# A change to a kernel

A Trainium2 kernel in Tile for eight cores. Each change is traced through the code before it is run; then its result is given, and at the end why.

## The inputs

From the reference program:

~~~python
D_MODEL = 1024
BATCH = 1
SEQ = 256
DEPTH = 2
D_MIX = D_MODEL
D_POOL = D_MIX // 2
D_HGRN = D_MIX - D_POOL
POOL_WINDOWS = (2, 4, 8, 16)
N_POOL_GROUPS = len(POOL_WINDOWS)
POOL_GROUP_DIM = D_POOL // N_POOL_GROUPS
HGRN_HEADS = 4
HGRN_HEAD_DIM = D_HGRN // HGRN_HEADS
CHUNK = 64
D_IN = D_POOL + 4 * D_HGRN
D_FF = ((8 * D_MODEL // 3 + 127) // 128) * 128
ALPHA = (2.0 * DEPTH) ** 0.25
BETA = (8.0 * DEPTH) ** -0.25
LN_EPS = 1e-5
RMS_EPS = 1e-6
kernel_name = "macaron_pool_hgrn2_deepnorm_hybrid"
_drawn_inputs = setup_float32
def setup_float32(seed: int = 0) -> dict:
    key = jax.random.key(0)
    ks = jax.random.split(key, 16)
    nrm = jax.random.normal
    f32 = jnp.float32
    x = nrm(ks[0], (BATCH, SEQ, D_MODEL), f32)
    w_in = nrm(ks[1], (DEPTH, D_MODEL, D_IN), f32) * D_MODEL ** -0.5
    pool_w = nrm(ks[2], (DEPTH, N_POOL_GROUPS, POOL_GROUP_DIM, POOL_GROUP_DIM), f32) * POOL_GROUP_DIM ** -0.5
    pool_scale = 1.0 + 0.02 * nrm(ks[3], (DEPTH, D_POOL), f32)
    lb_param = 0.5 * nrm(ks[4], (DEPTH, D_HGRN), f32)
    hgrn_norm_g = 1.0 + 0.02 * nrm(ks[5], (DEPTH, HGRN_HEAD_DIM), f32)
    w_out = nrm(ks[6], (DEPTH, D_MIX, D_MODEL), f32) * (D_MIX ** -0.5 * BETA)
    ffn1_gate = nrm(ks[7], (DEPTH, D_MODEL, D_FF), f32) * D_MODEL ** -0.5
    ffn1_up = nrm(ks[8], (DEPTH, D_MODEL, D_FF), f32) * D_MODEL ** -0.5
    ffn1_down = nrm(ks[9], (DEPTH, D_FF, D_MODEL), f32) * (D_FF ** -0.5 * BETA)
    ffn2_gate = nrm(ks[10], (DEPTH, D_MODEL, D_FF), f32) * D_MODEL ** -0.5
    ffn2_up = nrm(ks[11], (DEPTH, D_MODEL, D_FF), f32) * D_MODEL ** -0.5
    ffn2_down = nrm(ks[12], (DEPTH, D_FF, D_MODEL), f32) * (D_FF ** -0.5 * BETA)
    ln_g = 1.0 + 0.02 * nrm(ks[13], (DEPTH, 3, D_MODEL), f32)
    ln_b = 0.02 * nrm(ks[14], (DEPTH, 3, D_MODEL), f32)
    return {"x": x, "w_in": w_in, "pool_w": pool_w, "pool_scale": pool_scale, "lb_param": lb_param,
            "hgrn_norm_g": hgrn_norm_g, "w_out": w_out, "ffn1_gate": ffn1_gate, "ffn1_up": ffn1_up,
            "ffn1_down": ffn1_down, "ffn2_gate": ffn2_gate, "ffn2_up": ffn2_up, "ffn2_down": ffn2_down,
            "ln_g": ln_g, "ln_b": ln_b}
def setup_float32(seed=0):
    import zlib
    import numpy as np
    out = dict(_drawn_inputs(seed))
    spreads = {}
    factors = {'pool_scale': 8.0, 'hgrn_norm_g': 8.0}
    for name, (base, spread) in spreads.items():
        noise = np.random.default_rng([zlib.crc32(name.encode()), seed]).standard_normal(out[name].shape)
        drawn = base * np.exp(spread * noise) if base else spread * noise
        out[name] = __import__('jax').numpy.asarray(drawn.astype(out[name].dtype))
    for name, factor in factors.items():
        out[name] = (out[name] * factor).astype(out[name].dtype)
    return out
def setup_inputs():
    return {k: jnp.asarray(v).astype(jnp.bfloat16) for k, v in setup_float32(0).items()}
~~~

## The kernel

This version passes the check below.

~~~python
import ml_dtypes
import numpy as np
from concourse import mybir
import concourse.bass as bass
AF = mybir.ActivationFunctionType
ALU = mybir.AluOpType
BF = mybir.dt.bfloat16
F32 = mybir.dt.float32
I32 = mybir.dt.int32
ET = mybir.EngineType
GROUPS = [list(range(8))]
ALPHA = 4.0 ** 0.25
ALPHA_HI = float(np.float32(ALPHA).astype(ml_dtypes.bfloat16))
ALPHA_LO = ALPHA - ALPHA_HI
LN_EPS = 1e-5
RMS_EPS = 1e-6
FCH = [(0, 128), (128, 128), (256, 96)]
NLEV = 6
def input_shard_spec():
    ax = ("core_a", "core_b", "hbm")
    col = (None, None, ax)
    row = (None, ax, None)
    return {
        "ffn1_gate": col, "ffn1_up": col, "ffn1_down": row,
        "ffn2_gate": col, "ffn2_up": col, "ffn2_down": row,
    }
def _const_table():
    eye = np.eye(128, dtype=np.float32)
    s = np.arange(128)
    a = s[:, None] % 32
    b = np.arange(32)[None, :]
    masks = [(a == b)]
    for l in range(1, NLEV):
        m = 2 ** (l - 1)
        masks.append(((a // m) % 2 == 0) & (b // m == a // m + 1))
    msk = np.stack(masks, 1).astype(np.float32).reshape(128, NLEV * 32)
    blk = (s[:, None] // 32 == np.arange(128)[None, :] // 32).astype(np.float32)
    return np.concatenate(
        [eye, 0.5 * eye, ALPHA_HI * eye, ALPHA_LO * eye,
         np.ones((128, 128), np.float32), msk, blk], 1).astype(ml_dtypes.bfloat16)
def _stat_table():
    b = np.kron(np.eye(16), np.ones((8, 8))) / 1024
    eps = np.zeros((128, 2))
    eps[:, 1] = LN_EPS
    return np.concatenate([b, eps], 1).astype(np.float32)
def _pool_table():
    out = np.zeros((4, 128, 3, 128), np.float32)
    for g, w in enumerate((2, 4, 8, 16)):
        m = np.zeros((256, 256), np.float32)
        for t in range(256):
            lo = max(0, t - w + 1)
            m[lo:t + 1, t] = 1.0 / min(t + 1, w)
            m[t, t] -= 1.0
        out[g, :, 0] = m[:128, :128]
        out[g, :, 1] = m[128:, 128:]
        out[g, :, 2] = m[:128, 128:]
    return out.reshape(4 * 128, 3 * 128).astype(ml_dtypes.bfloat16)
def kernel(tc, ins, outs):
    nc = tc.nc
    V, A, P, T = nc.vector, nc.scalar, nc.gpsimd, nc.tensor
    pid = nc.partition_id()
    head = pid // 2
    other = pid + 1 - (pid % 2) * 2
    stab = nc.inline_tensor(_stat_table(), name="stab")
    ctab = nc.inline_tensor(_const_table(), name="ctab")
    ptab = nc.inline_tensor(_pool_table(), name="ptab")
    import contextlib
    st = contextlib.ExitStack()
    with st:
        sb = st.enter_context(tc.sbuf_pool(name="sb", bufs=1))
        wk = st.enter_context(tc.sbuf_pool(name="wk", bufs=1))
        ps = st.enter_context(tc.psum_pool(name="ps", bufs=2))
        ps1 = st.enter_context(tc.psum_pool(name="ps1", bufs=1))
        NC = 128 * 5 + NLEV * 32 + 128
        cst = sb.tile([128, NC], BF, name="cst")
        eye, half_eye = cst[:, 0:128], cst[:, 128:256]
        alpha_hi, alpha_lo = cst[:, 256:384], cst[:, 384:512]
        ones1 = cst[:, 512:640]
        msk = cst[:, 640:640 + NLEV * 32]
        blk = cst[:, 640 + NLEV * 32:NC]
        stt = sb.tile([128, 130], F32, name="stt")
        sumb, epsc = stt[:, 0:128], stt[:, 128:130]
        zero = sb.tile([128, 512], BF, name="zero")
        V.memset(zero[:], 0.0)
        pm = sb.tile([128, 3, 128], BF, name="pm")
        vec = sb.tile([128, 128], BF, name="vec")
        xin = sb.tile([128, 2, 1024], BF, name="xin")
        xv = ins["x"][0].rearrange("(h t) d -> t h d", h=2)
        dummy = sb.tile([128, 8], BF, name="dummy")
        A.activation(dummy[:], zero[:, 0:8], AF.Silu)
        nc.scalar.dma_start(out=cst[:, 0:128], in_=ctab[:, 0:128])
        nc.sync.dma_start(out=xin[:, 0, :], in_=xv[:, 0, :])
        V.memset(vec[:], 0.0)
        W, loads = {}, []
        def ld(cost, out, in_):
            loads.append((cost, out, in_))
        def load_ffn(l, f):
            wg = sb.tile([128, 8, 352], BF, name=f"wg{l}{f}")
            wu = sb.tile([128, 8, 352], BF, name=f"wu{l}{f}")
            wd = sb.tile([128, 3, 1024], BF, name=f"wd{l}{f}")
            g = ins[f"ffn{f}_gate"][l].rearrange("(k p) f -> p k f", p=128)
            u = ins[f"ffn{f}_up"][l].rearrange("(k p) f -> p k f", p=128)
            for k in (0, 4):
                ld(1.1, wg[:, k:k + 4, :], g[:, k:k + 4, :])
            if (l, f) == (0, 1):
                ld(0.8, xin[:, 1, :], xv[:, 1, :])
            for k in (0, 4):
                ld(1.1, wu[:, k:k + 4, :], u[:, k:k + 4, :])
            d = ins[f"ffn{f}_down"][l]
            for k in range(2):
                ld(0.8, wd[:, k, :], d[128 * k:128 * k + 128, :])
            ld(0.6, wd[0:96, 2, :], d[256:352, :])
            W[l, f] = (wg, wu, wd)
        def load_mix(l):
            w = ins["w_in"][l].rearrange("(k p) f -> p k f", p=128)
            wf = sb.tile([128, 8, 128], BF, name=f"wf{l}")
            wq = sb.tile([128, 8, 128], BF, name=f"wq{l}")
            wsg = sb.tile([128, 8, 64], BF, name=f"wsg{l}")
            wvu = sb.tile([128, 8, 256], BF, name=f"wvu{l}")
            wo = sb.tile([128, 1024], BF, name=f"wo{l}")
            pw = sb.tile([128, 64], BF, name=f"pw{l}")
            ld(1.45, wf[:], w[:, :, bass.ds(head * 128 + 1024, 128)])
            ld(1.45, wq[:], w[:, :, bass.ds(head * 128 + 512, 128)])
            ld(0.73, wvu[:, :, 0:64], w[:, :, bass.ds(pid * 64 + 1536, 64)])
            ld(0.73, wvu[:, :, 64:128], w[:, :, bass.ds(other * 64 + 1536, 64)])
            ld(1.45, wvu[:, :, 128:256], w[:, :, bass.ds(head * 128, 128)])
            ld(0.73, wsg[:], w[:, :, bass.ds(pid * 64 + 2048, 64)])
            pwv = ins["pool_w"][l].rearrange("g c d -> (g c) d")
            ld(0.1, pw[:], pwv[bass.ds(head * 128, 128), bass.ds((pid % 2) * 64, 64)])
            if l == 0:
                ld(0.3, pm[:], ptab[:, :].rearrange("(g s) (k t) -> g s k t", g=4, k=3)[bass.ds(head, 1)].squeeze(0))
            ld(0.38, wo[0:64, :], ins["w_out"][l][bass.ds(pid * 64 + 512, 64), :])
            ld(0.38, wo[64:128, :], ins["w_out"][l][bass.ds(pid * 64, 64), :])
            W[l, "m"] = (wf, wq, wsg, wvu, wo, pw)
        def issue(us, dep=None):
            while loads and us > 0:
                cost, out, in_ = loads.pop(0)
                i = nc.sync.dma_start(out=out, in_=in_)
                if dep is not None:
                    tc.add_manual_dep(i.ins, dep.ins.name, mybir.DependencyInfo(
                        mybir.DependencyClass.Sync, mybir.DependencyReason.DATA), reason="pace")
                us -= cost
        load_ffn(0, 1)
        issue(100)
        nc.scalar.dma_start(out=cst[:, 128:NC], in_=ctab[:, 128:NC])
        nc.scalar.dma_start(out=stt[:], in_=stab[:, :])
        nc.scalar.dma_start(out=vec[0:48, :], in_=ins["ln_g"].rearrange("l i (q f) -> (l i q) f", q=8))
        nc.scalar.dma_start(out=vec[48:96, :], in_=ins["ln_b"].rearrange("l i (q f) -> (l i q) f", q=8))
        nc.scalar.dma_start(out=vec[96:98, :], in_=ins["lb_param"][:, bass.ds(head * 128, 128)])
        nc.scalar.dma_start(out=vec[98:100, 0:64], in_=ins["hgrn_norm_g"][:, bass.ds((pid % 2) * 64, 64)])
        nc.scalar.dma_start(out=vec[98:100, 64:128], in_=ins["pool_scale"][:, bass.ds(pid * 64, 64)])
        load_mix(0)
        issue(1.4)
        load_ffn(0, 2)
        load_ffn(1, 1)
        load_mix(1)
        load_ffn(1, 2)
        vecT = sb.tile([128, 128], F32, name="vecT")
        lbt = sb.tile([128, 2], F32, name="lbt")
        lbc = sb.tile([128, 2], F32, name="lbc")
        gtab = {}
        def setup_vec():
            p = ps1.tile([128, 512], F32, tag="z", name="vps")
            T.matmul(p[:, 0:128], vec[:], eye, start=True, stop=True)
            A.copy(vecT[:], p[:, 0:128])
            V.tensor_tensor(lbt[:, 0:1], vecT[:, 97:98], vecT[:, 96:97], op=ALU.subtract)
            A.activation(lbt[:, 1:2], lbt[:, 0:1], AF.Tanh, scale=0.5)
            V.tensor_scalar(lbc[:, 0:1], lbt[:, 1:2], -0.25, 0.25, op0=ALU.mult, op1=ALU.add)
            V.tensor_scalar(lbc[:, 1:2], lbt[:, 1:2], 0.25, 0.75, op0=ALU.mult, op1=ALU.add)
        def setup_tab(cols):
            p = ps1.tile([128, 512], F32, tag="z", name="vps")
            for j, col in enumerate(cols):
                sel = sb.tile([128, 128], BF, name=f"sel{col}")
                P.tensor_copy(sel[:].rearrange("p (t q) -> p t q", q=8), erep(col))
                T.matmul(p[:, 128 * j:128 * j + 128], sel[:], vec[:], start=True, stop=True)
            t = sb.tile([128, len(cols), 128], BF, name=f"gtab{cols[0]}")
            A.copy(t[:].rearrange("p a b -> p (a b)"), p[:, 0:128 * len(cols)])
            for j, col in enumerate(cols):
                gtab[col] = t[:, j, :]
        def erep(col):
            return eye[:, col:col + 8].unsqueeze(1).broadcast_to([128, 16, 8])
        wm = {}
        for h in range(2):
            for i in range(8):
                n = max(64 >> i, 1)
                t = sb.tile([128, n, 4], F32, name=f"wm{h}_{i}")
                V.memset(t[:], 1.0)
                wm[h, i] = t
        sbig = {}
        for h in range(2):
            t = sb.tile([128, 128], BF, name=f"sbig{h}")
            P.memset(t[:], 0.0)
            sbig[h] = t
        xT, xown = {}, {}
        def load_x(h):
            xT[h] = sb.tile([128, 128, 8], BF, name=f"xT0{h}")
            for q4 in range(2):
                p = ps1.tile([128, 512], F32, tag=("z", "mx")[q4], name="xps")
                for j in range(4):
                    q = q4 * 4 + j
                    T.matmul(p[:, j * 128:(j + 1) * 128], xin[:, h, q * 128:(q + 1) * 128], eye, start=True, stop=True)
                for j in range(2):
                    q = q4 * 4 + j * 2
                    dst = xT[h][:, :, q:q + 2].rearrange("p t q -> p q t")
                    src = p[:, j * 256:(j + 1) * 256].rearrange("p (q t) -> p q t", q=2)
                    if q4:
                        V.tensor_copy(dst, src)
                    else:
                        A.copy(dst, src)
            xown[h] = sb.tile([128, 128], BF, name=f"xo0{h}")
            P.tensor_copy(xown[h][:], xT[h][:].rearrange("p t q -> p (t q)")[:, bass.ds(pid * 128, 128)])
        def filler(n):
            p = ps1.tile([128, 512], F32, tag="mx", name="fill")
            for _ in range(n):
                T.matmul(p[:], zero[:, 0:128], zero[:], start=True, stop=True)
        sent = {}
        def send(cc, k, l, i, h, part):
            recv = bufs["rv", l, i, h]
            inc = cc.remote_dma_broadcast_einops(recv[:], part[:], remote_sem=cc.sems[2 * k],
                                                 rearrange="R (S t) (q f) -> S (t q) R f", sizes=dict(S=8, q=8))
            cc.wait_inc(cc.sems[2 * k], inc, acquire=[recv[:]])
        def x1(l, i, h, ident):
            recv = bufs["rv", l, i, h]
            z = ps1.tile([128, 512], F32, tag="z", name="z")
            T.matmul(z[:, 0:128], xown[h][:], alpha_hi, start=True, stop=False)
            T.matmul(z[:, 0:128], xown[h][:], alpha_lo, start=False, stop=False)
            for r in range(8):
                T.matmul(z[:, 0:128], ident, recv[:, r, :], start=False, stop=(r == 7))
            st = wk.tile([128, 2], F32, tag=f"st{h}", name="st")
            jk = wk.tile([128, 128], BF, tag=f"jk{h}", name="jk")
            A.activation(jk[:], z[:, 0:128], AF.Copy, accum_out=st[:, 0:1])
            A.activation(jk[:], z[:, 0:128], AF.Square, accum_out=st[:, 1:2])
            sent[h] = (z, st)
        def x2a(l, i, h):
            z, st = sent[h]
            T.matmul(z[:, 128:130], sumb, st[:], start=True, stop=True)
            mb = wk.tile([128, 2], F32, tag=f"mb{h}", name="mb")
            v = wk.tile([128, 1], F32, tag=f"var{h}", name="var")
            rstd = wk.tile([128, 1], F32, tag=f"rs{h}", name="lnr")
            z3 = wk.tile([128, 128], F32, tag=f"z3{h}", name="z3")
            V.tensor_tensor(mb[:], z[:, 128:130], epsc, op=ALU.add)
            V.scalar_tensor_tensor(v[:], mb[:, 0:1], mb[:, 0:1], mb[:, 1:2], op0=ALU.mult, op1=ALU.subtract, reverse1=True)
            P.tensor_tensor(rstd[:], v[:], mhalf[:], op=ALU.pow)
            col = (l * 3 + i) * 8
            V.scalar_tensor_tensor(z3[:], z[:, 0:128], mb[:, 0:1], gtab[col], op0=ALU.subtract, op1=ALU.mult)
            sent[h] = (z, z3, rstd)
        def x2b(cc, k, l, i, h):
            ag = cc.sems[2 * k + 1]
            s, z3, rstd = sent[h]
            col = 48 + (l * 3 + i) * 8
            xo = sb.tile([128, 128], BF, name=f"xo{l}{i}{h}")
            if l == 1 and i == 2:
                last_op = V.scalar_tensor_tensor(xo[:], z3[:], rstd[:], gtab[col], op0=ALU.mult, op1=ALU.add)
                nat = bufs["ag", l, i, h]
                inc = cc.remote_dma_broadcast_einops(nat[:], xo[:], remote_sem=ag, repeat="R (t q) f -> S (R t) (q f)", sizes=dict(q=8))
                cc.wait_inc(ag, inc, acquire=[nat[:]])
                nc.sync.dma_start(out=outs[0][0, 128 * h:128 * h + 128, :], in_=nat[:])
            else:
                zn = wk.tile([128, 128], BF, tag=f"zn{h}", name="zn")
                V.tensor_scalar(zn[:], z3[:], rstd[:], None, op0=ALU.mult)
                T.matmul(s[:, 256:384], vec[:], erep(col), start=True, stop=False)
                T.matmul(s[:, 256:384], zn[:], eye, start=False, stop=True)
                last_op = V.tensor_copy(xo[:], s[:, 256:384])
                xt = bufs["ag", l, i, h]
                inc = cc.remote_dma_broadcast_einops(xt[:].rearrange("p (r t) q -> p r (t q)", r=8), xo[:], remote_sem=ag,
                                                     repeat="R p f -> S p R f")
                cc.wait_inc(ag, inc, acquire=[xt[:]])
                xT[h], xown[h] = xt, xo
            issue(1.8, last_op)
        def evac(part, c, dn):
            o = part[:, c * 256:(c + 1) * 256]
            return V.tensor_copy(o, dn[:, 0:256]) if c % 2 == 0 else A.copy(o, dn[:, 0:256])
        def ffn(cc, k, l, f, h):
            wg, wu, wd = W[l, f]
            i = 0 if f == 1 else 2
            hT = wk.tile([128, 3, 128], BF, tag=f"hT{h}", name="hT")
            x = xT[h]
            gus = [None] * 3
            def mm(j, a, ks):
                o, n = FCH[j]
                for q in ks:
                    T.matmul(gus[j][0:n, a, :], (wg, wu)[a][:, q, o:o + n], x[:, :, q], start=(q == 0), stop=(q == 7))
            def act(j):
                n = FCH[j][1]
                sg = wk.tile([128, 128], BF, tag=f"sg{h}{j}", name="sg")
                A.activation(sg[0:n, :], gus[j][0:n, 0, :], AF.Silu)
                V.tensor_tensor(hT[0:n, j, :], gus[j][0:n, 1, :], sg[0:n, :], op=ALU.mult)
            first = (l, f) == (0, 1)
            for j in range(3):
                if first and h:
                    gus[j] = ps.tile([128, 2, 128], F32, tag="dn", name="gu", bufs=3)
                else:
                    gus[j] = ps.tile([128, 2, 128], F32, tag="gu", name="gu", bufs=3)
                if not first:
                    mm(j, 0, range(4))
                    yield
                    mm(j, 0, range(4, 8))
                    yield
                    mm(j, 1, range(4))
                    yield
                    mm(j, 1, range(4, 8))
                    act(j)
                    yield
            if first:
                for a in range(2):
                    for ks in (range(0, 4), range(4, 8)):
                        for j in range(3):
                            mm(j, a, ks)
                    yield
                for j in range(3):
                    act(j)
            part = wk.tile([128, 1024], BF, tag=f"part{h}", name="part")
            dns = {}
            def down(c, js):
                if c not in dns:
                    dns[c] = ps.tile([128, 512], F32, tag="dn", name="dn", bufs=3)
                for j in js:
                    n = FCH[j][1]
                    T.matmul(dns[c][:, 0:256], hT[0:n, j, :], wd[0:n, j, c * 256:(c + 1) * 256], start=(j == 0), stop=(j == 2))
                return evac(part, c, dns[c]) if 2 in js else None
            down(0, (0, 1))
            down(1, (0, 1))
            down(0, (2,))
            down(1, (2,))
            if not first:
                yield
            down(2, (0, 1, 2))
            e = down(3, (0, 1, 2))
            send(cc, k, l, i, h, part)
            issue(1.8, e)
            yield
            x1(l, i, h, half_eye)
            yield
            x2a(l, i, h)
            yield
            x2b(cc, k, l, i, h)
            yield
        carry = {}
        def mixer(cc, k, l, h):
            wf, wq, wsg, wvu, wo, pw = W[l, "m"]
            x = xT[h]
            QA = wk.tile([128, 9, 128], BF, tag=f"QA{h}", name="QA")
            KB = wk.tile([128, 9, 128], BF, tag=f"KB{h}", name="KB")
            fp = ps.tile([128, 2, 128], F32, tag="gu", name="fp", bufs=3)
            for q in range(8):
                T.matmul(fp[:, 0, :], wf[:, q, :], x[:, :, q], start=(q == 0), stop=(q == 7))
            for q in range(8):
                T.matmul(fp[:, 1, :], wq[:, q, :], x[:, :, q], start=(q == 0), stop=(q == 7))
            th = wk.tile([128, 128], F32, tag=f"th{h}", name="th")
            A.activation(th[:], fp[:, 0, :], AF.Tanh, scale=0.5)
            fg = wm[h, 0][:, :, 1:3]
            th3 = th[:].rearrange("p (n e) -> p n e", e=2)
            kb3 = KB[:, 0, :]
            if l == 0:
                V.tensor_scalar(fg, th3, 0.5, 0.5, op0=ALU.mult, op1=ALU.add)
                V.tensor_scalar(kb3, th[:], -0.5, 0.5, op0=ALU.mult, op1=ALU.add)
            else:
                kf = wk.tile([128, 128], F32, tag=f"kf{h}", name="kf")
                V.tensor_scalar(fg, th3, lbc[:, 0:1], lbc[:, 1:2], op0=ALU.mult, op1=ALU.add)
                V.tensor_scalar(kf[:], th[:], -1.0, 1.0, op0=ALU.mult, op1=ALU.add)
                V.tensor_tensor(kb3, kf[:], lbc[:, 0:1].to_broadcast([128, 128]), op=ALU.mult)
            A.activation(QA[:, 0, :], fp[:, 1, :], AF.Copy, scale=128.0 ** -0.5)
            V.tensor_tensor(QA[:, 1, :].rearrange("p (n e) -> p n e", e=2), QA[:, 0, :].rearrange("p (n e) -> p n e", e=2), fg, op=ALU.mult)
            P.tensor_copy(KB[:, 1, :], KB[:, 0, :])
            yield
            vp = ps.tile([128, 512], F32, tag="dn", name="vp", bufs=3)
            for q in range(8):
                T.matmul(vp[:, 0:256], x[:, :, q], wvu[:, q, :], start=(q == 0), stop=(q == 7))
            gp = ps.tile([128, 2, 128], F32, tag="gu", name="gp", bufs=3)
            for q in range(8):
                T.matmul(gp[0:64, 0, :], wsg[:, q, :], x[:, :, q], start=(q == 0), stop=(q == 7))
            vu = wk.tile([128, 256], BF, tag=f"vu{h}", name="vu")
            A.copy(vu[:], vp[:, 0:256])
            sg = wk.tile([128, 128], BF, tag=f"sgm{h}", name="sgm")
            A.activation(sg[0:64, :], gp[0:64, 0, :], AF.Silu)
            pp = ps.tile([128, 2, 128], F32, tag="gu", name="pp", bufs=3)
            T.matmul(pp[:, 0, :], vu[:, 128:256], pm[:, h, :], start=True, stop=(h == 0))
            if h == 1:
                T.matmul(pp[:, 0, :], carry["vu"][:, 128:256], pm[:, 2, :], start=False, stop=True)
            pt = wk.tile([128, 128], BF, tag=f"pt{h}", name="pt")
            A.copy(pt[:], pp[:, 0, :])
            T.matmul(pp[64:128, 1, :], pw[:], pt[:], start=True, stop=True)
            yT = wk.tile([128, 128], BF, tag=f"yT{h}", name="yT")
            A.activation(yT[64:128, :], pp[64:128, 1, :], AF.Copy, scale=vecT[64:128, 98 + l:99 + l])
            yield
            for i in range(7):
                m = 1 << i
                w = wm[h, i]
                n = 64 >> i
                if i < 6:
                    wn = wm[h, i + 1]
                    V.tensor_tensor(wn[:, :, 1:3], w[:, :, 1].rearrange("p (n e) -> p n e", e=2),
                                    w[:, :, 2].rearrange("p (n e) -> p n e", e=2), op=ALU.mult)
                lv = i + 1
                sh = [128, n, 2, m]
                def v4(tile, lev):
                    return tile[:, lev, :].rearrange("p (n e m) -> p n e m", e=2, m=m)
                V.tensor_tensor(v4(QA, lv + 1), v4(QA, lv), w[:, :, 0:2].unsqueeze(3).broadcast_to(sh), op=ALU.mult)
                P.tensor_tensor(v4(KB, lv + 1), v4(KB, lv), w[:, :, 2:4].unsqueeze(3).broadcast_to(sh), op=ALU.mult)
            yield
            sp = ps1.tile([128, NLEV, 32], F32, tag="mx", name="sp")
            for lv in range(NLEV):
                for b in range(4):
                    c = slice(32 * b, 32 * b + 32)
                    T.matmul(sp[c, lv, :], KB[:, lv, c], QA[:, lv, c], start=True, stop=True)
            sm = wk.tile([128, NLEV, 32], BF, tag=f"sm{h}", name="sm")
            V.tensor_tensor(sm[:].rearrange("p l t -> p (l t)"), sp[:].rearrange("p l t -> p (l t)"), msk, op=ALU.mult)
            sd = wk.tile([128, 32], F32, tag=f"sd{h}", name="sd")
            V.tensor_reduce(sd[:], sm[:].rearrange("p l t -> p t l"), axis=mybir.AxisListType.X, op=ALU.add)
            sx = wk.tile([128, 128], BF, tag=f"sx{h}", name="sx")
            V.tensor_tensor(sx[:].rearrange("p (a t) -> p a t", a=4), sd[:].unsqueeze(1).broadcast_to([128, 4, 32]),
                            blk.rearrange("p (a t) -> p a t", a=4), op=ALU.mult)
            bp = ps.tile([128, 2, 128], F32, tag="dn", name="bp", bufs=3)
            T.matmul(bp[0:32, 0, 32:64], KB[:, 6, 0:32], QA[:, 6, 32:64], start=True, stop=True)
            T.matmul(bp[64:96, 0, 96:128], KB[:, 6, 64:96], QA[:, 6, 96:128], start=True, stop=True)
            T.matmul(bp[0:64, 0, 64:128], KB[:, 7, 0:64], QA[:, 7, 64:128], start=True, stop=True)
            A.copy(sbig[h][0:32, 32:64], bp[0:32, 0, 32:64])
            A.copy(sbig[h][64:96, 96:128], bp[64:96, 0, 96:128])
            A.copy(sbig[h][0:64, 64:128], bp[0:64, 0, 64:128])
            if h == 1:
                T.matmul(bp[:, 1, :], carry["k"], QA[:, 8, :], start=True, stop=True)
                sc = wk.tile([128, 128], BF, tag="sc", name="sc")
                A.copy(sc[:], bp[:, 1, :])
            yield
            op = ps.tile([128, 2, 128], F32, tag="gu", name="op", bufs=3)
            T.matmul(op[:, 0, :], vu[:, 0:128], sx[:], start=True, stop=False)
            T.matmul(op[:, 0, :], vu[:, 0:128], sbig[h][:], start=False, stop=(h == 0))
            if h == 1:
                T.matmul(op[:, 0, :], carry["vu"][:, 0:128], sc[:], start=False, stop=True)
            if h == 0:
                carry["k"], carry["vu"] = KB[:, 8, :], vu
            o2 = wk.tile([128, 128], BF, tag=f"o2{h}", name="o2")
            A.activation(o2[:], op[:, 0, :], AF.Square)
            og = wk.tile([128, 128], BF, tag=f"og{h}", name="og")
            V.scalar_tensor_tensor(og[0:64, :], op[0:64, 0, :], vecT[0:64, 98 + l:99 + l], sg[0:64, :], op0=ALU.mult, op1=ALU.mult)
            rs = ps1.tile([128, 512], F32, tag="mx", name="rs")
            T.matmul(rs[:, 0:1], o2[:], ones1[:, 0:1], start=True, stop=True)
            yield
            rv = wk.tile([128, 1], F32, tag=f"rvv{h}", name="rvv")
            V.tensor_scalar(rv[:], rs[:, 0:1], 1.0 / 128, RMS_EPS, op0=ALU.mult, op1=ALU.add)
            rstd = wk.tile([128, 1], F32, tag=f"rstd{h}", name="rstd")
            P.tensor_tensor(rstd[:], rv[:], mhalf[:], op=ALU.pow)
            dg = wk.tile([128, 128], BF, tag=f"dg{h}", name="dg")
            V.tensor_tensor(dg[:], eye, rstd[:].to_broadcast([128, 128]), op=ALU.mult)
            T.matmul(rs[0:64, 128:256], ones1[:, 0:64], dg[:], start=True, stop=True)
            V.tensor_tensor(yT[0:64, :], og[0:64, :], rs[0:64, 128:256], op=ALU.mult)
            part = wk.tile([128, 1024], BF, tag=f"part{h}", name="part")
            for c in range(4):
                dn = ps.tile([128, 512], F32, tag="dn", name="dn", bufs=3)
                T.matmul(dn[:, 0:256], yT[:], wo[:, c * 256:(c + 1) * 256], start=True, stop=True)
                e = evac(part, c, dn)
            send(cc, k, l, 1, h, part)
            issue(1.8, e)
            yield
            x1(l, 1, h, eye)
            yield
            x2a(l, 1, h)
            yield
            x2b(cc, k, l, 1, h)
            yield
        bufs = {}
        for l in range(2):
            for i in range(3):
                for h in range(2):
                    bufs["rv", l, i, h] = sb.tile([128, 8, 128], BF, name=f"rv{l}{i}{h}")
                    if (l, i) == (1, 2):
                        bufs["ag", l, i, h] = sb.tile([128, 1024], BF, name=f"nat{h}")
                    else:
                        bufs["ag", l, i, h] = sb.tile([128, 128, 8], BF, name=f"xT{l}{i}{h}")
        mhalf = sb.tile([128, 1], F32, name="mhalf")
        V.memset(mhalf[:], -0.5)
        with tc.collective(replica_groups=GROUPS, sems=24, shared_outs=[b[:] for b in bufs.values()]) as cc, \
                tc.manual_schedule(engines={ET.PE}):
            def go(g, n=1):
                for _ in range(n):
                    next(g)
            def tail(new, old):
                go(new, 9); go(old)
                go(new, 3); go(old)
                go(new); go(old)
                go(new)
            filler(7)
            load_x(0)
            fa, fb = ffn(cc, 0, 0, 1, 0), ffn(cc, 1, 0, 1, 1)
            go(fa)
            load_x(1)
            go(fb)
            go(fa)
            setup_vec()
            setup_tab((0, 8, 16))
            setup_tab((24, 32, 40, 88))
            go(fb)
            go(fa)
            go(fb)
            go(fa, 3)
            for l in range(2):
                if l == 1:
                    fb = ffn(cc, 7, l, 1, 1)
                    tail(fb, fa)
                ma = mixer(cc, 6 * l + 2, l, 0)
                mb = mixer(cc, 6 * l + 3, l, 1)
                go(ma, 2); go(fb)
                go(ma); go(fb, 2)
                go(ma, 2)
                go(mb, 1); go(ma)
                go(mb, 1); go(ma)
                go(mb, 1); go(ma, 2)
                go(mb, 3)
                fa = ffn(cc, 6 * l + 4, l, 2, 0)
                tail(fa, mb)
                fb = ffn(cc, 6 * l + 5, l, 2, 1)
                tail(fb, fa)
                if l == 0:
                    fa = ffn(cc, 6, 1, 1, 0)
                    tail(fa, fb)
                else:
                    go(fb, 3)
~~~

## The check

Each version is built for the chip and then run in the instruction-level simulator with its race detector on. The run must end, and the outputs must be finite and agree with the reference within bounds. A version can fail by a data race, a semaphore race, a deadlock, NaN or inf, wrong values, a read of memory that it has not written, or a refusal by the build. The simulator fills memory that was never written with NaN and refuses most reads of bytes that still belong to an earlier tile. Tile gives a tile its slot at its first write; tiles of one tag take their slots in the order in which the code first writes them, while other ready work may be reordered; a deadlock over slots is found when the kernel is built. The race detector takes semaphore waits and drains, with what follows from them, as order. Queue order serves between TensorE's matmuls and transposes, except in the row-tile case below; on another engine it does not order a compute instruction's write after an earlier compute instruction's read, whatever the distance. It also counts as data races, when nothing orders them, two engines on one PSUM bank and 32-partition quadrant, reads included; two matmuls from different row tiles of one tiling mode into one bank and quadrant; and two Pool instructions in which different Q7 cores both read or both write the same 16 partitions, the cores being counted from each operand's start partition. A wait on an engine's compute instruction covers its earlier compute instructions. Most reads of SBUF or PSUM bytes last written under another tensor's name are refused, padding included.

## Change 1, to the kernel above

~~~diff
--- before.py
+++ after.py
@@ -16,6 +16,7 @@
 RMS_EPS = 1e-6
 FCH = [(0, 128), (128, 128), (256, 96)]
 NLEV = 6
+AG_LOADS = {(0, 0, 0): 2.2, (0, 0, 1): 3.0, (0, 1, 0): 3.2, (1, 0, 1): 2.2, (1, 1, 0): 3.2}
 def input_shard_spec():
     ax = ("core_a", "core_b", "hbm")
     col = (None, None, ax)
@@ -34,10 +35,9 @@
         m = 2 ** (l - 1)
         masks.append(((a // m) % 2 == 0) & (b // m == a // m + 1))
     msk = np.stack(masks, 1).astype(np.float32).reshape(128, NLEV * 32)
-    blk = (s[:, None] // 32 == np.arange(128)[None, :] // 32).astype(np.float32)
     return np.concatenate(
         [eye, 0.5 * eye, ALPHA_HI * eye, ALPHA_LO * eye,
-         np.ones((128, 128), np.float32), msk, blk], 1).astype(ml_dtypes.bfloat16)
+         np.ones((128, 128), np.float32), msk], 1).astype(ml_dtypes.bfloat16)
 def _stat_table():
     b = np.kron(np.eye(16), np.ones((8, 8))) / 1024
     eps = np.zeros((128, 2))
@@ -71,13 +71,12 @@
         wk = st.enter_context(tc.sbuf_pool(name="wk", bufs=1))
         ps = st.enter_context(tc.psum_pool(name="ps", bufs=2))
         ps1 = st.enter_context(tc.psum_pool(name="ps1", bufs=1))
-        NC = 128 * 5 + NLEV * 32 + 128
+        NC = 128 * 5 + NLEV * 32
         cst = sb.tile([128, NC], BF, name="cst")
         eye, half_eye = cst[:, 0:128], cst[:, 128:256]
         alpha_hi, alpha_lo = cst[:, 256:384], cst[:, 384:512]
         ones1 = cst[:, 512:640]
-        msk = cst[:, 640:640 + NLEV * 32]
-        blk = cst[:, 640 + NLEV * 32:NC]
+        msk = cst[:, 640:NC]
         stt = sb.tile([128, 130], F32, name="stt")
         sumb, epsc = stt[:, 0:128], stt[:, 128:130]
         zero = sb.tile([128, 512], BF, name="zero")
@@ -142,13 +141,14 @@
                 us -= cost
         load_ffn(0, 1)
         issue(100)
-        nc.scalar.dma_start(out=cst[:, 128:NC], in_=ctab[:, 128:NC])
-        nc.scalar.dma_start(out=stt[:], in_=stab[:, :])
-        nc.scalar.dma_start(out=vec[0:48, :], in_=ins["ln_g"].rearrange("l i (q f) -> (l i q) f", q=8))
-        nc.scalar.dma_start(out=vec[48:96, :], in_=ins["ln_b"].rearrange("l i (q f) -> (l i q) f", q=8))
-        nc.scalar.dma_start(out=vec[96:98, :], in_=ins["lb_param"][:, bass.ds(head * 128, 128)])
-        nc.scalar.dma_start(out=vec[98:100, 0:64], in_=ins["hgrn_norm_g"][:, bass.ds((pid % 2) * 64, 64)])
-        nc.scalar.dma_start(out=vec[98:100, 64:128], in_=ins["pool_scale"][:, bass.ds(pid * 64, 64)])
+        def late_consts():
+            nc.scalar.dma_start(out=cst[:, 128:NC], in_=ctab[:, 128:NC])
+            nc.scalar.dma_start(out=stt[:], in_=stab[:, :])
+            nc.scalar.dma_start(out=vec[0:48, :], in_=ins["ln_g"].rearrange("l i (q f) -> (l i q) f", q=8))
+            nc.scalar.dma_start(out=vec[48:96, :], in_=ins["ln_b"].rearrange("l i (q f) -> (l i q) f", q=8))
+            nc.scalar.dma_start(out=vec[96:98, :], in_=ins["lb_param"][:, bass.ds(head * 128, 128)])
+            nc.scalar.dma_start(out=vec[98:100, 0:64], in_=ins["hgrn_norm_g"][:, bass.ds((pid % 2) * 64, 64)])
+            nc.scalar.dma_start(out=vec[98:100, 64:128], in_=ins["pool_scale"][:, bass.ds(pid * 64, 64)])
         load_mix(0)
         issue(1.4)
         load_ffn(0, 2)
@@ -266,7 +266,7 @@
                                                      repeat="R p f -> S p R f")
                 cc.wait_inc(ag, inc, acquire=[xt[:]])
                 xT[h], xown[h] = xt, xo
-            issue(1.8, last_op)
+            issue(AG_LOADS.get((l, i, h), 0), last_op)
         def evac(part, c, dn):
             o = part[:, c * 256:(c + 1) * 256]
             return V.tensor_copy(o, dn[:, 0:256]) if c % 2 == 0 else A.copy(o, dn[:, 0:256])
@@ -327,7 +327,7 @@
             down(2, (0, 1, 2))
             e = down(3, (0, 1, 2))
             send(cc, k, l, i, h, part)
-            issue(1.8, e)
+            issue(1.4 if first else 3.4, e)
             yield
             x1(l, i, h, half_eye)
             yield
@@ -340,7 +340,7 @@
             wf, wq, wsg, wvu, wo, pw = W[l, "m"]
             x = xT[h]
             QA = wk.tile([128, 9, 128], BF, tag=f"QA{h}", name="QA")
-            KB = wk.tile([128, 9, 128], BF, tag=f"KB{h}", name="KB")
+            KB = wk.tile([128, 8, 128], BF, tag=f"KB{h}", name="KB")
             fp = ps.tile([128, 2, 128], F32, tag="gu", name="fp", bufs=3)
             for q in range(8):
                 T.matmul(fp[:, 0, :], wf[:, q, :], x[:, :, q], start=(q == 0), stop=(q == 7))
@@ -361,18 +361,34 @@
                 V.tensor_tensor(kb3, kf[:], lbc[:, 0:1].to_broadcast([128, 128]), op=ALU.mult)
             A.activation(QA[:, 0, :], fp[:, 1, :], AF.Copy, scale=128.0 ** -0.5)
             V.tensor_tensor(QA[:, 1, :].rearrange("p (n e) -> p n e", e=2), QA[:, 0, :].rearrange("p (n e) -> p n e", e=2), fg, op=ALU.mult)
-            P.tensor_copy(KB[:, 1, :], KB[:, 0, :])
+            for i in range(7):
+                m = 1 << i
+                w = wm[h, i]
+                n = 64 >> i
+                if i < 6:
+                    wn = wm[h, i + 1]
+                    V.tensor_tensor(wn[:, :, 1:3], w[:, :, 1].rearrange("p (n e) -> p n e", e=2),
+                                    w[:, :, 2].rearrange("p (n e) -> p n e", e=2), op=ALU.mult)
+                sh = [128, n, 2, m]
+                def v4(tile, lev):
+                    return tile[:, lev, :].rearrange("p (n e m) -> p n e m", e=2, m=m)
+                if i < 6 or h == 1:
+                    V.tensor_tensor(v4(QA, i + 2), v4(QA, i + 1), w[:, :, 0:2].unsqueeze(3).broadcast_to(sh), op=ALU.mult)
+                if i < 6 or h == 0:
+                    P.tensor_tensor(v4(KB, i + 1), v4(KB, i), w[:, :, 2:4].unsqueeze(3).broadcast_to(sh), op=ALU.mult)
+            yield
+            gp = ps.tile([128, 2, 128], F32, tag="gu", name="gp", bufs=3)
+            for q in range(8):
+                T.matmul(gp[0:64, 0, :], wsg[:, q, :], x[:, :, q], start=(q == 0), stop=(q == 7))
+            sg = wk.tile([128, 128], BF, tag=f"sgm{h}", name="sgm")
+            A.activation(sg[0:64, :], gp[0:64, 0, :], AF.Silu)
             yield
             vp = ps.tile([128, 512], F32, tag="dn", name="vp", bufs=3)
             for q in range(8):
                 T.matmul(vp[:, 0:256], x[:, :, q], wvu[:, q, :], start=(q == 0), stop=(q == 7))
-            gp = ps.tile([128, 2, 128], F32, tag="gu", name="gp", bufs=3)
-            for q in range(8):
-                T.matmul(gp[0:64, 0, :], wsg[:, q, :], x[:, :, q], start=(q == 0), stop=(q == 7))
             vu = wk.tile([128, 256], BF, tag=f"vu{h}", name="vu")
             A.copy(vu[:], vp[:, 0:256])
-            sg = wk.tile([128, 128], BF, tag=f"sgm{h}", name="sgm")
-            A.activation(sg[0:64, :], gp[0:64, 0, :], AF.Silu)
+            yield
             pp = ps.tile([128, 2, 128], F32, tag="gu", name="pp", bufs=3)
             T.matmul(pp[:, 0, :], vu[:, 128:256], pm[:, h, :], start=True, stop=(h == 0))
             if h == 1:
@@ -383,37 +399,17 @@
             yT = wk.tile([128, 128], BF, tag=f"yT{h}", name="yT")
             A.activation(yT[64:128, :], pp[64:128, 1, :], AF.Copy, scale=vecT[64:128, 98 + l:99 + l])
             yield
-            for i in range(7):
-                m = 1 << i
-                w = wm[h, i]
-                n = 64 >> i
-                if i < 6:
-                    wn = wm[h, i + 1]
-                    V.tensor_tensor(wn[:, :, 1:3], w[:, :, 1].rearrange("p (n e) -> p n e", e=2),
-                                    w[:, :, 2].rearrange("p (n e) -> p n e", e=2), op=ALU.mult)
-                lv = i + 1
-                sh = [128, n, 2, m]
-                def v4(tile, lev):
-                    return tile[:, lev, :].rearrange("p (n e m) -> p n e m", e=2, m=m)
-                V.tensor_tensor(v4(QA, lv + 1), v4(QA, lv), w[:, :, 0:2].unsqueeze(3).broadcast_to(sh), op=ALU.mult)
-                P.tensor_tensor(v4(KB, lv + 1), v4(KB, lv), w[:, :, 2:4].unsqueeze(3).broadcast_to(sh), op=ALU.mult)
-            yield
             sp = ps1.tile([128, NLEV, 32], F32, tag="mx", name="sp")
             for lv in range(NLEV):
                 for b in range(4):
                     c = slice(32 * b, 32 * b + 32)
-                    T.matmul(sp[c, lv, :], KB[:, lv, c], QA[:, lv, c], start=True, stop=True)
+                    T.matmul(sp[c, lv, :], KB[:, max(lv - 1, 0), c], QA[:, lv, c], start=True, stop=True)
             sm = wk.tile([128, NLEV, 32], BF, tag=f"sm{h}", name="sm")
             V.tensor_tensor(sm[:].rearrange("p l t -> p (l t)"), sp[:].rearrange("p l t -> p (l t)"), msk, op=ALU.mult)
-            sd = wk.tile([128, 32], F32, tag=f"sd{h}", name="sd")
-            V.tensor_reduce(sd[:], sm[:].rearrange("p l t -> p t l"), axis=mybir.AxisListType.X, op=ALU.add)
-            sx = wk.tile([128, 128], BF, tag=f"sx{h}", name="sx")
-            V.tensor_tensor(sx[:].rearrange("p (a t) -> p a t", a=4), sd[:].unsqueeze(1).broadcast_to([128, 4, 32]),
-                            blk.rearrange("p (a t) -> p a t", a=4), op=ALU.mult)
             bp = ps.tile([128, 2, 128], F32, tag="dn", name="bp", bufs=3)
-            T.matmul(bp[0:32, 0, 32:64], KB[:, 6, 0:32], QA[:, 6, 32:64], start=True, stop=True)
-            T.matmul(bp[64:96, 0, 96:128], KB[:, 6, 64:96], QA[:, 6, 96:128], start=True, stop=True)
-            T.matmul(bp[0:64, 0, 64:128], KB[:, 7, 0:64], QA[:, 7, 64:128], start=True, stop=True)
+            T.matmul(bp[0:32, 0, 32:64], KB[:, 5, 0:32], QA[:, 6, 32:64], start=True, stop=True)
+            T.matmul(bp[64:96, 0, 96:128], KB[:, 5, 64:96], QA[:, 6, 96:128], start=True, stop=True)
+            T.matmul(bp[0:64, 0, 64:128], KB[:, 6, 0:64], QA[:, 7, 64:128], start=True, stop=True)
             A.copy(sbig[h][0:32, 32:64], bp[0:32, 0, 32:64])
             A.copy(sbig[h][64:96, 96:128], bp[64:96, 0, 96:128])
             A.copy(sbig[h][0:64, 64:128], bp[0:64, 0, 64:128])
@@ -423,12 +419,15 @@
                 A.copy(sc[:], bp[:, 1, :])
             yield
             op = ps.tile([128, 2, 128], F32, tag="gu", name="op", bufs=3)
-            T.matmul(op[:, 0, :], vu[:, 0:128], sx[:], start=True, stop=False)
-            T.matmul(op[:, 0, :], vu[:, 0:128], sbig[h][:], start=False, stop=(h == 0))
+            T.matmul(op[:, 0, :], vu[:, 0:128], sbig[h][:], start=True, stop=False)
             if h == 1:
-                T.matmul(op[:, 0, :], carry["vu"][:, 0:128], sc[:], start=False, stop=True)
+                T.matmul(op[:, 0, :], carry["vu"][:, 0:128], sc[:], start=False, stop=False)
+            for lv in range(NLEV):
+                for b in range(4):
+                    c = slice(32 * b, 32 * b + 32)
+                    T.matmul(op[:, 0, c], vu[c, 0:128], sm[c, lv, :], start=False, stop=(lv == NLEV - 1 and b == 3))
             if h == 0:
-                carry["k"], carry["vu"] = KB[:, 8, :], vu
+                carry["k"], carry["vu"] = KB[:, 7, :], vu
             o2 = wk.tile([128, 128], BF, tag=f"o2{h}", name="o2")
             A.activation(o2[:], op[:, 0, :], AF.Square)
             og = wk.tile([128, 128], BF, tag=f"og{h}", name="og")
@@ -444,13 +443,14 @@
             V.tensor_tensor(dg[:], eye, rstd[:].to_broadcast([128, 128]), op=ALU.mult)
             T.matmul(rs[0:64, 128:256], ones1[:, 0:64], dg[:], start=True, stop=True)
             V.tensor_tensor(yT[0:64, :], og[0:64, :], rs[0:64, 128:256], op=ALU.mult)
+            yield
             part = wk.tile([128, 1024], BF, tag=f"part{h}", name="part")
             for c in range(4):
                 dn = ps.tile([128, 512], F32, tag="dn", name="dn", bufs=3)
                 T.matmul(dn[:, 0:256], yT[:], wo[:, c * 256:(c + 1) * 256], start=True, stop=True)
                 e = evac(part, c, dn)
             send(cc, k, l, 1, h, part)
-            issue(1.8, e)
+            issue(3.4, e)
             yield
             x1(l, 1, h, eye)
             yield
@@ -474,24 +474,25 @@
             def go(g, n=1):
                 for _ in range(n):
                     next(g)
-            def tail(new, old):
-                go(new, 9); go(old)
+            def tail(new, old, n=5):
+                go(new, n); go(old)
                 go(new, 3); go(old)
-                go(new); go(old)
+                go(new, 10 - n); go(old)
                 go(new)
             filler(7)
             load_x(0)
             fa, fb = ffn(cc, 0, 0, 1, 0), ffn(cc, 1, 0, 1, 1)
             go(fa)
             load_x(1)
+            late_consts()
             go(fb)
             go(fa)
+            go(fb)
+            go(fa)
+            go(fb)
             setup_vec()
             setup_tab((0, 8, 16))
             setup_tab((24, 32, 40, 88))
-            go(fb)
-            go(fa)
-            go(fb)
             go(fa, 3)
             for l in range(2):
                 if l == 1:
@@ -499,15 +500,24 @@
                     tail(fb, fa)
                 ma = mixer(cc, 6 * l + 2, l, 0)
                 mb = mixer(cc, 6 * l + 3, l, 1)
-                go(ma, 2); go(fb)
-                go(ma); go(fb, 2)
+                go(ma)
+                go(fb)
                 go(ma, 2)
-                go(mb, 1); go(ma)
-                go(mb, 1); go(ma)
-                go(mb, 1); go(ma, 2)
-                go(mb, 3)
+                go(fb)
+                go(ma)
+                go(fb)
+                go(ma, 2)
+                go(mb, 2)
+                go(ma, 2)
+                go(mb, 2)
+                go(ma)
+                go(mb)
+                go(ma)
+                go(mb)
+                go(ma)
+                go(mb, 2)
                 fa = ffn(cc, 6 * l + 4, l, 2, 0)
-                tail(fa, mb)
+                tail(fa, mb, 8)
                 fb = ffn(cc, 6 * l + 5, l, 2, 1)
                 tail(fb, fa)
                 if l == 0:
~~~

### Trace

1. The diff in its order.
 - `AG_LOADS`: new table of load budgets by (l, i, h).
 - `_const_table`, `NC`, `msk`: `blk` goes; `cst` ends at 640 + 192 = 832 columns.
 - `late_consts()`: seven scalar-queue DMAs into `cst[:, 128:NC]`, `stt` and `vec` become a function called later.
 - `x2b`: `issue(1.8, last_op)` becomes `issue(AG_LOADS.get((l, i, h), 0), last_op)`.
 - `ffn`: `issue(1.8, e)` becomes `issue(1.4 if first else 3.4, e)`.
 - `mixer`: `KB` has 8 levels; the level ladder moves to segment 1; gate, value and pool parts become segments 2, 3 and 4.
 - Scores: KB indices drop by one; `sd` and `sx` go; 24 matmuls with 32-row operands go into `op` (tag `gu`).
 - `mixer`: a yield before `part`; `issue(3.4, e)`.
 - `tail(new, old, n=5)` and the main schedule are rewritten.

2. Constants. `ctab` has 5*128 + 6*32 = 832 columns, equal to the new `NC`, so `cst[:, 128:NC]` and `ctab[:, 128:NC]` match. No `blk` read remains once `sx` is gone. Closed.

3. `late_consts` runs after `load_x(1)`. Does anything read those bytes earlier? `load_x` uses `eye`, which is `cst[:, 0:128]` and is loaded near the top. `filler` reads `zero`. `setup_vec` and `setup_tab` read `vec` later; `x1` reads `alpha_hi` and `half_eye`, and `x2a` reads `sumb`, later still. `gtab` is filled before `go(fa, 3)`, whose middle step is the first `x2a`. Closed by the call order.

4. KB renumbering. Old level 1 was a copy of level 0. New level j equals old level j+1 for j ≥ 0. In `sp`, `max(lv - 1, 0)` gives 0, 0, 1, 2, 3, 4 against old 0, 1, 2, 3, 4, 5: the same values. `bp` uses 5, 5, 6 for old 6, 6, 7. `carry["k"]` is level 7, written at i=6 under `if i < 6 or h == 0`. `QA[:, 8, :]` is read only for h=1 and written under `if i < 6 or h == 1`. Each level has a writer; closed.

5. Generator counts. The first `ffn` has segments: a=0, a=1, send, x1, x2a, x2b, six in all. The other `ffn` has 12 + 1 + 1 = 14 up to the send; `tail` gives n + 3 + (10-n) + 1 = 14, and three to the old one. The mixer has 11 segments; `ma` gets 1+2+1+2+2+1+1+1 = 11, and `mb` gets 2+2+1+1+2 = 8, plus three in `tail`. No StopIteration. Closed.

6. Load pacing: is each weight DMA written in the code before its reader? The queue after `issue(100)` is empty. `load_mix(0)` appends, in order: `wf` 1.45, `wq` 1.45, `wvu` 0.73, 0.73, 1.45, `wsg` 0.73, `pw` 0.1, `pm` 0.3, `wo` 0.38, 0.38. `issue` pops while `us > 0`.
 - `issue(1.4)` after `load_mix(0)`: `wf`, leaving -0.05.
 - Third `go(fa)`, budget 1.4: `wq`, leaving -0.05.
 - Third `go(fb)`, budget 1.4: `wvu` 0.73 leaves 0.67; the second 0.73 leaves -0.06.
 - `go(fa, 3)` reaches `x2b` with (0,0,0), budget 2.2: `wvu` 1.45 leaves 0.75, `wsg` leaves 0.02, `pw` leaves -0.08. Stop.
 `pm` now heads the queue and has not been issued.

7. Who reads `pm` first? The l=0 schedule: `go(ma)` is segment 1 (`wf`, `wq`: issued). `go(fb)` is x1, with no issue. `go(ma, 2)` is segment 2 (`wsg`: issued) and segment 3 (`wvu`: all three issued). `go(fb)` is x2a, with no issue. `go(ma)` is segment 4: `T.matmul(pp[:, 0, :], vu[:, 128:256], pm[:, h, :], start=True, stop=(h == 0))`. Only the next `go(fb)` runs `x2b` with (0,0,1), budget 3.0, which pops `pm`. So the sole writer of `pm` comes after its first read.

8. Could another writer or the old counting save it? `pm` has no memset; its only write is the `ld(0.3, pm[:], ...)` entry. With the old budgets the count is: `wf`; then 1.8 pops `wq` and one `wvu`; 1.8 pops two `wvu`; 1.8 pops `wsg` (1.07), `pw` (0.97), `pm` (0.67), `wo` (0.29), `wo` (-0.09). All of it preceded the mixer, so the method of counting agrees with the passing kernel. In the new code a read that precedes the write in the code has no write to depend on, and the later DMA is at best ordered behind the read. `tc.tile_pool` slots are given at first write, so at the read the tile has no written bytes. The read finds memory never written, NaN in the simulator, on every core and every schedule.

9. Later budgets. (0,0,1) at 3.0 pops `pm`, both `wo` (1.94 left) and both `wg02` halves; `wo` is read in segment 8, after that. So the miss is `pm`, h=0, l=0.

10. The 24 new matmuls. `T.matmul(op[:, 0, c], vu[c, 0:128], sm[c, lv, :], ...)` contracts over 32 partitions starting at 0, 32, 64 or 96, so b = 0..3 are four row tiles. Each writes all 128 partitions of columns c in the one bank of `op`. First trips: lv=0, b=0 on row tile 0 into columns 0:32; b=1 on row tile 32 into columns 32:64, same bank and quadrants. Does anything order b=0 against b=1? They are adjacent on the TensorE queue, and no other engine stands between them. The Trainium skill's PSUM page states that different row tiles cannot access one bank at the same time and that software must separate them; disjoint columns do not help. Queue order does not serve across these row tiles, so this is a data race as the check counts them.

11. Accumulation there. `sbig` opens with `start=True` over all 128 columns, so the bits are set and the later `start=False` matmuls add. Values alone would be right; the race is the trouble.

12. Weighing. Two faults stand: the read of `pm` before its only write (step 7) and the row-tile race in `op` (step 10). Both are certain. The `pm` read is in mixer segment 4, while the `op` matmuls are in segment 6 of the same generator, later on the in-order PE stream, and a build-time or simulator refusal of the unwritten read precedes them. The forecast is a failure by reading `pm` before anything has been written to it, with the PSUM race as second candidate.

Verdict before the run: it reads memory that it has not written, or goes out of bounds (chance of passing: 2 in 100).

### Result

The version read memory that it had not written, or went out of bounds.

~~~text
concourse.bass_interp.WorkerFailure: Worker process crashed during simulation: 1 (exit code 1), 2 (exit code 1), 3 (exit code 1), 4 (exit code 1), 5 (exit code 1), 6 (exit code 1), 7 (exit code 1), 8 (exit code 1)
Worker 1 raised RuntimeError: Attempt to read data for sbuf tensor pm_117 (id: 9) accessed memory that's uninitialized
(The other workers' errors are in this exception's `raised`, and on stderr.)
~~~

## Trying a fix

Step 7 found it: pm_117 in the message is `pm`, whose one DMA follows its reader in segment 4. Budget (0,0,0) must reach `pm` itself, so 2.2 becomes 2.4. Step 10's row-tile race is mended too: full 128-row contractions over zero-padded masked scores need neither `blk` nor `sx`.

~~~diff
--- before.py
+++ after.py
@@ -17,5 +17,5 @@
 FCH = [(0, 128), (128, 128), (256, 96)]
 NLEV = 6
-AG_LOADS = {(0, 0, 0): 2.2, (0, 0, 1): 3.0, (0, 1, 0): 3.2, (1, 0, 1): 2.2, (1, 1, 0): 3.2}
+AG_LOADS = {(0, 0, 0): 2.4, (0, 0, 1): 3.0, (0, 1, 0): 3.2, (1, 0, 1): 2.2, (1, 1, 0): 3.2}
 def input_shard_spec():
     ax = ("core_a", "core_b", "hbm")
@@ -187,9 +187,12 @@
                 V.memset(t[:], 1.0)
                 wm[h, i] = t
-        sbig = {}
+        sbig, smbig = {}, {}
         for h in range(2):
             t = sb.tile([128, 128], BF, name=f"sbig{h}")
             P.memset(t[:], 0.0)
             sbig[h] = t
+            t = sb.tile([128, NLEV, 128], BF, name=f"smbig{h}")
+            P.memset(t[:], 0.0)
+            smbig[h] = t
         xT, xown = {}, {}
         def load_x(h):
@@ -405,6 +408,8 @@
                     c = slice(32 * b, 32 * b + 32)
                     T.matmul(sp[c, lv, :], KB[:, max(lv - 1, 0), c], QA[:, lv, c], start=True, stop=True)
-            sm = wk.tile([128, NLEV, 32], BF, tag=f"sm{h}", name="sm")
-            V.tensor_tensor(sm[:].rearrange("p l t -> p (l t)"), sp[:].rearrange("p l t -> p (l t)"), msk, op=ALU.mult)
+            sm = smbig[h]
+            for b in range(4):
+                c = slice(32 * b, 32 * b + 32)
+                V.tensor_tensor(sm[c, :, c], sp[c, :, :], msk[c, :].rearrange("p (l t) -> p l t", l=NLEV), op=ALU.mult)
             bp = ps.tile([128, 2, 128], F32, tag="dn", name="bp", bufs=3)
             T.matmul(bp[0:32, 0, 32:64], KB[:, 5, 0:32], QA[:, 6, 32:64], start=True, stop=True)
@@ -424,7 +429,5 @@
                 T.matmul(op[:, 0, :], carry["vu"][:, 0:128], sc[:], start=False, stop=False)
             for lv in range(NLEV):
-                for b in range(4):
-                    c = slice(32 * b, 32 * b + 32)
-                    T.matmul(op[:, 0, c], vu[c, 0:128], sm[c, lv, :], start=False, stop=(lv == NLEV - 1 and b == 3))
+                T.matmul(op[:, 0, :], vu[:, 0:128], sm[:, lv, :], start=False, stop=(lv == NLEV - 1))
             if h == 0:
                 carry["k"], carry["vu"] = KB[:, 7, :], vu
~~~

With 2.4, `pw` leaves 0.12 and `pm` is popped before the mixer; recounting the later budgets puts every weight before its reader. The six level matmuls contract 128 rows with zeros off the diagonal blocks, so the sum stands and no row tiles differ. The two padded tiles add 3 KiB per partition, which should fit. What remains is a fault later in the new schedule that the early stop hid. Chance of passing: 82 in 100.

The patched version passed the check.

The run confirms that the two mends together pass; the patched version was not run on a chip. It cures the early read of `pm`. The row-tile mend was not tested alone, so no run proves that it was needed. It keeps `sd`, `sx` and `blk` out, but gives up part of the change: four masked multiplies replace one, and the 24 short matmuls become six over all 128 rows, with zero padding in two further tiles.

## Why change 1 failed

The rule that decides the case comes from the code and the message: of the writes to a tile, Tile by itself makes a read wait only for those that stand before it in code order, and `issue` places a load there only if the budgets reach it. Before the change, the budgets of 1.8 brought `pm` out before the mixer.

A second rule, from the check, bears on `op`: queue order does not serve between TensorE writes from different row tiles of one tiling mode into one bank and quadrant. The earlier `sx` form kept all 128 rows in one contraction. No run reported this race.

On a chip the matmul would take whatever bytes SBUF held in place of the pooling matrix, so the results would be harmed; not run there.

The trace in hindsight. Step 7 decided it, resting on the budget count of step 6. Recounted, step 6's leftovers (-0.05, -0.05, -0.06, -0.08) hold, as do the old budgets in step 8 and the segment counts in step 5.

Step 10's row-tile race in `op` was not reached by the failing run, and no run tested it alone. The PSUM page of the Trainium skill supports it. The patched version does not have it: it replaces the 24 matmuls of 32 rows by six, `T.matmul(op[:, 0, :], vu[:, 0:128], sm[:, lv, :], start=False, stop=(lv == NLEV - 1))`, over all 128 rows.

To carry over. When a change alters load budgets or the place of a reader in a paced queue, recount the pops up to each reader, and check that every load is issued, in code order, before the first read of the bytes it brings.
